# A change to a kernel

A Trainium2 kernel in Tile. Each change is traced through the code before it is run; then its result is given, and at the end why.

## The inputs

From the reference program:

~~~python
D_MODEL = 1024
BATCH = 1
SEQ = 256
DEPTH = 1
D_MIX = D_MODEL
ATT_WIDTH = D_MIX // 2
RET_WIDTH = D_MIX - ATT_WIDTH
ATT_HEADS = 8
ATT_KV_HEADS = 2
ATT_HEAD_DIM = ATT_WIDTH // ATT_HEADS
IDX_HEADS = 4
IDX_DIM = 64
TOPK_MAX = 256
Q_BLOCK = 128
RET_HEADS = 4
RET_HEAD_DIM = RET_WIDTH // RET_HEADS
RET_CHUNK = 128
ROPE_BASE = 10000.0
N_BUCKETS = 32
MAX_DISTANCE = 128
N_EXPERTS = 32
TOP_K = 4
D_FF = D_MODEL
SWIGLU_ALPHA = 1.702
SWIGLU_LIMIT = 7.0
MOE_BLOCK = 256
LN_EPS = 1e-5
DN_ALPHA = (2 * DEPTH) ** 0.25
DN_BETA = (8 * DEPTH) ** -0.25
IN_SPLITS = (ATT_WIDTH, ATT_KV_HEADS * ATT_HEAD_DIM, ATT_KV_HEADS * ATT_HEAD_DIM,
             IDX_HEADS * IDX_DIM, IDX_DIM, IDX_HEADS,
             RET_WIDTH, RET_WIDTH, RET_WIDTH, RET_WIDTH)
D_IN = sum(IN_SPLITS)
kernel_name = "dsa_retention_hybrid_moe_deepnorm"
_drawn_inputs = setup_inputs
def setup_inputs(seed: int = 0) -> dict:
    key = jax.random.key(seed)
    ks = jax.random.split(key, 20)
    f32 = jnp.float32
    D = D_MODEL
    nrm = lambda k, s: jax.random.normal(k, s, f32)
    col_scale = np.ones((D_IN,), np.float32)
    offs = np.concatenate([[0], np.cumsum(IN_SPLITS)])
    for j in (2, 8):
        col_scale[offs[j]:offs[j + 1]] = DN_BETA
    w_in = nrm(ks[3], (DEPTH, D, D_IN)) * D ** -0.5 * jnp.asarray(col_scale)
    return {
        "x": nrm(ks[0], (BATCH, SEQ, D)),
        "c": nrm(ks[1], (BATCH, D)),
        "rel_bias": nrm(ks[2], (N_BUCKETS, ATT_HEADS)) * 0.5,
        "w_ada": nrm(ks[4], (DEPTH, D, 6 * D)) * D ** -0.5 * 0.2,
        "b_ada": nrm(ks[5], (DEPTH, 6 * D)) * 0.01,
        "w_in": w_in,
        "ret_norm_g": 1.0 + 0.05 * nrm(ks[6], (DEPTH, RET_WIDTH)),
        "w_out": nrm(ks[7], (DEPTH, D_MIX, D)) * D_MIX ** -0.5 * DN_BETA,
        "ln1_g": 1.0 + 0.05 * nrm(ks[8], (DEPTH, D)),
        "ln1_b": 0.01 * nrm(ks[9], (DEPTH, D)),
        "w_router": nrm(ks[10], (DEPTH, D, N_EXPERTS)) * D ** -0.5,
        "b_router": 0.01 * nrm(ks[11], (DEPTH, N_EXPERTS)),
        "w_gate_up": nrm(ks[12], (DEPTH, N_EXPERTS, D, 2 * D_FF)) * D ** -0.5 * DN_BETA,
        "b_gate_up": 0.01 * nrm(ks[13], (DEPTH, N_EXPERTS, 2 * D_FF)),
        "w_down": nrm(ks[14], (DEPTH, N_EXPERTS, D_FF, D)) * D_FF ** -0.5 * DN_BETA,
        "b_down": 0.01 * nrm(ks[15], (DEPTH, N_EXPERTS, D)),
        "ln2_g": 1.0 + 0.05 * nrm(ks[16], (DEPTH, D)),
        "ln2_b": 0.01 * nrm(ks[17], (DEPTH, D)),
    }
def setup_inputs(seed=0):
    import zlib
    import numpy as np
    out = dict(_drawn_inputs(seed))
    spreads = {}
    factors = {'b_ada': 4.021,
     'ret_norm_g': 4.169,
     'ln1_b': 4.172,
     'b_router': 7.644,
     'b_gate_up': 25.749,
     'b_down': 8.0,
     'ln2_b': 5.761,
     'rel_bias': 2.757}
    for name, (base, spread) in spreads.items():
        noise = np.random.default_rng([zlib.crc32(name.encode()), seed]).standard_normal(out[name].shape)
        drawn = base * np.exp(spread * noise) if base else spread * noise
        out[name] = __import__('jax').numpy.asarray(drawn.astype(out[name].dtype))
    for name, factor in factors.items():
        out[name] = (out[name] * factor).astype(out[name].dtype)
    return out
~~~

## The kernel

This version passes the check below. Parts that the changes do not touch are left out, as marked.

~~~python
import math
from contextlib import ExitStack
import numpy as np
import concourse.bass as bass
import concourse.tile as tile
from concourse import mybir
F32 = mybir.dt.float32
F32R = mybir.dt.float32r
I32 = mybir.dt.int32
AF = mybir.ActivationFunctionType
OP = mybir.AluOpType
AX = mybir.AxisListType
SEQ, D, H = 256, 1024, 8
E, FF, CAP = 32, 1024, 64
LIMIT = CAP
NEG, PICKED, PAD = -1.0e30, -3.0e38, 3.0e38
ALPHA = 2.0 ** 0.25
EPS = 1e-5
RING = 6
DBG = None
MODS = 2
SPLIT = 192
def constants():
    f = np.float32
    i = np.arange(128)
    ident = np.eye(128, dtype=f)
    flip = ident[::-1].copy()
    below = (i[:, None] < i[None, :]).astype(f)
    acausal = np.where(i[None, :] > i[:, None], f(NEG), f(0))
    inv = (f(1.0) / (f(10000.0) ** (np.arange(0, 128, 2, dtype=f) / f(128)))).astype(f)
    ang = (np.arange(SEQ, dtype=f)[:, None] * inv[None, :]).astype(f).T
    cos = np.concatenate([np.cos(ang), np.cos(ang)]).astype(f)
    sin = np.concatenate([np.sin(ang), -np.sin(ang)]).astype(f)
    cst = np.concatenate([ident, flip, below, acausal, cos, sin], 1)
    u = 255 - np.arange(384)
    n = np.maximum(u, 0)
    nf = np.maximum(n, 1).astype(f)
    large = 16 + (np.log(nf / f(16)) / f(math.log(8.0)) * f(16)).astype(np.int32)
    bucket = np.where(n < 16, n, np.minimum(large, 31))
    hot = np.zeros((33, 384), f)
    hot[bucket, np.arange(384)] = 1
    hot[:, u < 0] = 0
    hot[32, u < 0] = 1
    lg = np.log(1.0 - 2.0 ** (-5.0 - np.arange(4)))
    dec = np.zeros((1, 4 * 384))
    for h in range(4):
        dec[0, h * 384:h * 384 + 256] = np.exp(lg[h] * np.arange(256)) * 128 ** -0.5
        dec[0, h * 384 + 256:(h + 1) * 384] = np.exp(-lg[h] * i)
    return {"cst": cst.astype(f), "hot": hot, "dec": dec.astype(f)}
def layer(ctx, tc, t, out):
    nc = tc.nc
    V, A, G, T = nc.vector, nc.scalar, nc.gpsimd, nc.tensor
    keep = ctx.enter_context(tc.tile_pool(name="keep", bufs=1))
    ring = ctx.enter_context(tc.tile_pool(name="ring", bufs=RING))
    psum = ctx.enter_context(tc.tile_pool(name="psum", bufs=2, space=bass.MemoryType.PSUM))
    dram = ctx.enter_context(tc.tile_pool(name="dram", bufs=1, space=bass.MemoryType.DRAM))
    pre = ExitStack()
    wk = pre.enter_context(tc.tile_pool(name="wk", bufs=1))
    def dbg(name, ap):
        if DBG is not None and name in DBG:
            nc.gpsimd.dma_start(out=DBG[name], in_=ap)
    def ps(tag, shape=(128, 512), name=None):
        return psum.tile(list(shape), F32, name=name or "ps_" + tag, tag=tag, bufs=4 if tag == "g" else 2)
    def mm(o, l, r, start=True, stop=True):
        T.matmul(o, l, r, start=start, stop=stop)
    def sb(name, *shape, pool=None, dt=F32, bufs=1, tag=None):
        return (pool or wk).tile(list(shape), dt, name=name, tag=tag or name, bufs=bufs)
    load = nc.sync.dma_start
    small = A.dma_start
    def spare(name, i, dt=F32):
        return ring.tile([128, 2048], dt, name=name, tag=f"x{i}", bufs=1)
    def rtile():
        return ring.tile([128, 2048], F32, name="w", tag="w", bufs=RING)
    scr7 = spare("scr7", 7).rearrange("p (i c) -> p i c", i=4)
    scr8, scr9, scr10 = spare("scr8", 8), spare("scr9", 9), spare("scr10", 10)
    scr6 = spare("scr6", 6)
    ident = sb("ident", 128, 128, pool=keep)
    small(out=ident, in_=t["cst"][:, 0:128])
    c8 = sb("c8", 8, 128)
    small(out=c8, in_=t["c"].rearrange("o (k p) -> (o k) p", p=128))
# ... lines 81 to 87 left out
    slots = sb("slots", 128, CAP, pool=keep)
    G.iota(slots, pattern=[[1, CAP]], base=1, channel_multiplier=0, allow_small_or_imprecise_dtypes=True)
    if LIMIT < CAP:
        G.memset(slots[:, LIMIT:], -1.0)
# ... lines 92 to 95 left out
    pc = ps("t")
    T.transpose(pc[:, 0:8], sg, ident[0:8, 0:8])
    cT = sb("cT", 128, 8, 32)
    V.tensor_copy(cT, pc[:, 0:8, None].to_broadcast([128, 8, 32]))
    mods, b_ada = {}, {}
    def mod_bias(part):
        b_ada[part] = sb("b_ada", 128, 512)
        G.memset(b_ada[part], 0.0)
        small(out=b_ada[part][0:128:32], in_=t["b_ada"][0, part * 2048:(part + 1) * 2048].rearrange("(a b) -> a b", b=512))
    def mod_step(part, k):
        if k == 0:
            mods[part] = ps("s", name="pm")
        pm = mods[part]
        w = rtile()
        load(out=w, in_=t["w_ada"][0, k * 128:(k + 1) * 128, part * 2048:(part + 1) * 2048])
        for j in range(4):
            mm(pm[32 * j:32 * j + 32], cT[:, k], w[:, j * 512:(j + 1) * 512], k == 0, k == 7)
    def mod_row(part):
        row = sb("modrow", 128, 512, pool=keep)
        V.tensor_add(row, mods[part], b_ada[part])
        return row
    def mod_cols(row, lo, n):
        pt = ps("t", (128, 4, 128), name="pmt")
        for b in range(4):
            T.transpose(pt[:, b], row[:, b * 128:(b + 1) * 128], ident)
        col = sb(f"mc{lo}{n}", 128, n, 4, bufs=2)
        V.tensor_copy(col, pt.rearrange("p b (j q) -> p j b q", q=32)[:, lo:lo + n, :, 0])
        return col
    def bcast_row(dst, row, j, add):
        pb = ps("t", name="pb")
        mm(pb, ident[:, 32 * j:32 * j + 1].to_broadcast([128, 128]), row)
        V.tensor_scalar(dst, pb, add, None, op0=OP.add)
    mod_bias(0)
# ... lines 129 to 132 left out
    fd = dram.tile([8, 384], F32, name="fd")
    nc.gpsimd.dma_start(out=fd, in_=f8)
    hank = sb("hank", 128, H, 256, tag="k8a")
    fap = fd[:]
    nc.gpsimd.dma_start(out=hank, in_=bass.AP(tensor=fap.tensor, offset=fap.offset, ap=[[1, 128], [384, H], [1, 256]]))
    dec = scr9[0:1, 0:1536]
    small(out=dec, in_=t["dec"])
# ... lines 140 to 156 left out
    pb = ps("t")
    T.transpose(pb[:, 0:16], ln8, ident[0:16, 0:16])
    A.activation(lnc, pb[:, 0:16], AF.Copy)
    cst = sb("cst", 128, 896)
# ... lines 161 to 171 left out
    for b in range(8):
        if b % 2 == 0:
            xT.append(ps("g", (128, 2, 256), name="xT"))
        for s in range(2):
            T.transpose(xT[b // 2][:, b % 2, s * 128:(s + 1) * 128], xn[s][:, b * 128:(b + 1) * 128], ident)
    bias = sb("bias", 128, H, 256, pool=keep, tag="nn")
    for h in range(0, H, 2):
        pb = ps("t", (128, 2, 256), name="pbias")
        mm(pb, flip, hank[:, h:h + 2])
        A.activation(bias[:, h:h + 2], pb, AF.Copy)
    row = mod_row(0)
    ca = mod_cols(row, 0, 4)
    sha = ca[:, 0:2].rearrange("p a b -> p (a b)")
    sc1 = sb("sc1", 128, 8)
    V.tensor_scalar(sc1, ca[:, 2:4].rearrange("p a b -> p (a b)"), 1.0, None, op0=OP.add)
    hh = spare("hh", 0, F32R).rearrange("p (k t) -> p k t", k=8)
    hl = spare("hl", 1, F32R).rearrange("p (k t) -> p k t", k=8)
    for b in range(8):
        src = xT[b // 2][:, b % 2]
        if b % 2 == 0:
            f2 = sb("hfull", 128, 2, 256, bufs=2, tag="zT")
        f = f2[:, b % 2]
        A.activation(f, src, AF.Identity, bias=sha[:, b:b + 1], scale=sc1[:, b:b + 1])
        V.tensor_copy(hh[:, b], f)
        V.tensor_sub(hl[:, b], f, hh[:, b].bitcast(F32))
    queue = [(p, k) for p in (1, 2) for k in range(8)]
    def mod_next(n=1):
        for p, k in queue[:n]:
            mod_step(p, k)
        del queue[:n]
    nsplit = [0]
    def split(w, views):
        i = nsplit[0]
        nsplit[0] += 1
        hi = spare("whi", 2 + 2 * (i % 2), F32R)
        lo = spare("wlo", 3 + 2 * (i % 2), F32R)
        for src, dst in views:
            A.activation(dst(hi), src, AF.Copy)
            (G if i % 4 == 3 and i < 13 else V).tensor_tensor(dst(lo), src, dst(hi).bitcast(F32), op=OP.subtract)
        return hi, lo
    def w_in(c0, n):
        w = rtile()
        wv = w[:, 0:8 * n].rearrange("p (k c) -> p k c", k=8)
        load(out=wv, in_=t["w_in"][0, :, c0:c0 + n].rearrange("(k p) c -> p k c", p=128))
        hi, lo = split(w, [(w[:, 0:8 * n], lambda d: d[:, 0:8 * n])])
        return [d[:, 0:8 * n].rearrange("p (k c) -> p k c", k=8) for d in (hi, lo)]
    def w_in_q(r):
        w = rtile()
        wv = w.rearrange("p (k g c) -> p k g c", k=8, g=2)
        for g in range(2):
            load(out=wv[:, :, g], in_=t["w_in"][0, :, 256 * g + 64 * r:256 * g + 64 * r + 128]
                 .rearrange("(k p) c -> p k c", p=128))
        hi, lo = split(w, [(wv[:, :, :, 64 * b:64 * b + 64],
                            lambda d, b=b: d.rearrange("p (b k g c) -> p b k g c", b=2, k=8, g=2)[:, b])
                           for b in range(2)])
        return [d.rearrange("p (b k c) -> p b k c", b=2, k=8) for d in (hi, lo)]
    def proj_t(po, w, c0, m):
        hi, lo = w
        for k in range(8):
            mm(po, hi[:, k, c0:c0 + m], hh[:, k], k == 0, False)
            mm(po, hi[:, k, c0:c0 + m], hl[:, k], False, False)
        for k in range(8):
            mm(po, lo[:, k, c0:c0 + m], hh[:, k], False, k == 7)
    def proj_n(po, w, s):
        hi, lo = w
        ss = slice(s * 128, (s + 1) * 128)
        for k in range(8):
            mm(po, hh[:, k, ss], hi[:, k], k == 0, False)
            mm(po, hl[:, k, ss], hi[:, k], False, False)
        for k in range(8):
            mm(po, hh[:, k, ss], lo[:, k], False, k == 7)
    w = w_in(1024, 68)
    pk = ps("g")
# ... lines 245 to 258 left out
    for s in range(2):
        T.transpose(pw[:, 4 * s:4 * s + 4], wiT[:, s * 128:(s + 1) * 128], ident[0:4, 0:4])
    wi = sb("wi", 128, 8)
    V.tensor_scalar(wi, pw[:, 0:8], 0.0625, None, op0=OP.mult)
    score = []
    for s in range(2):
# ... lines 265 to 286 left out
        V.tensor_scalar(sc, sc, PICKED, NEG, op0=OP.not_equal, op1=OP.mult)
    qaT = sb("qaT", 128, 4, 256, tag="k4a")
    for r in range(0, 4, 2):
        hi, lo = w_in_q(r)
# ... lines 291 to 309 left out
        for b2 in range(2):
# ... lines 311 to 323 left out
    def softmax(s, r):
        n = 128 * (s + 1)
        for g in range(2):
# ... lines 327 to 345 left out
            for b in range(2):
                for k in range(s + 1):
                    T.transpose(pp[:, b, k * 128:(k + 1) * 128], lg[:, b, k * 128:(k + 1) * 128], ident)
            c0 = 0 if s == 0 else 128
            A.activation(pt_[g][:, r:r + 2, c0:c0 + n], pp[:, :, 0:n], AF.Copy)
    qrT = rotary(rot[:, 0], 1092, 0)
# ... lines 352 to 376 left out
    for r in range(0, 4, 2):
        po = ps("g", (128, 2, 256), name="po")
        for b in range(2):
            for g in range(2):
                o = po[64 * g:64 * g + 64, b]
                mm(o, va[:, 0, 64 * g:64 * g + 64], pt_[g][:, r + b, 0:256], True, False)
                mm(o[:, 128:256], va[:, 1, 64 * g:64 * g + 64], pt_[g][:, r + b, 256:384], False, True)
        pos.append(po)
    at = scr9[:, 0:1536].rearrange("p (h c) -> p h c", h=4)
# ... lines 386 to 395 left out
    def cat(k, src):
        A.activation(ch[:, k:k + 2], src, AF.Copy)
        V.tensor_sub(cl[:, k:k + 2], src, ch[:, k:k + 2].bitcast(F32))
# ... lines 399 to 401 left out
    for s in range(2):
        po = ps("g", (128, 4, 128), name="po")
        for h in range(4):
            mm(po[:, h], at[:, h, s * 128:(s + 1) * 128], vr[:, 0, h * 128:(h + 1) * 128], True, s == 0)
            if s:
                mm(po[:, h], at[:, h, 256:384], vr[:, 1, h * 128:(h + 1) * 128], False, True)
        st = sb("st", 128, 4, 6, bufs=2)
        mv = sb("mv", 128, 4, 2, bufs=2)
        for h in range(4):
            V.bn_stats(st[:, h], po[:, h])
            V.bn_aggr(mv[:, h], st[:, h])
        sd = sb("sd", 128, 4, bufs=2)
        A.activation(sd, mv[:, :, 1], AF.Sqrt, bias=epsc)
        V.reciprocal(sd, sd)
        for h in range(4):
            V.tensor_scalar(rn[:, s, h * 128:(h + 1) * 128], po[:, h], mv[:, h, 0:1], sd[:, h:h + 1],
                            op0=OP.subtract, op1=OP.mult)
        V.tensor_mul(rn[:, s], rn[:, s], gr[:, s])
    nn = sb("nn", 128, 2, D, pool=keep, tag="nn")
# ... lines 421 to 433 left out
    for r in range(0, 4, 2):
        w = rtile()
        wv = w.rearrange("p (b c) -> p b c", b=2)
        for g in range(2):
# ... lines 438 to 440 left out
    for h in range(0, 4, 2):
        w = rtile()
        load(out=w.rearrange("p (b c) -> p b c", b=2), in_=t["w_out"][0, 512 + 128 * h:512 + 128 * (h + 2), :]
             .rearrange("(b p) c -> p b c", p=128))
# ... lines 445 to 461 left out
    w_ha = sb("w_ha", 128, 8, E)
    V.tensor_tensor(w_ha, w_rt, ha[:, :, None].to_broadcast([128, 8, E]), op=OP.mult)
    def out_proj(ks, s, j):
        ss, js = slice(s * 128, (s + 1) * 128), slice(j * 512, (j + 1) * 512)
        for k in ks:
            hi, lo = [d.rearrange("p (b c) -> p b c", b=2)[:, k % 2, js] for d in wos[k // 2]]
            mm(pz[s][j], ch[:, k, ss], hi, k == 0, False)
            mm(pz[s][j], cl[:, k, ss], hi, False, False)
            mm(pz[s][j], ch[:, k, ss], lo, False, k == 7)
    def out_all(k2):
        for s in range(2):
            for j in range(2):
                out_proj((2 * k2, 2 * k2 + 1), s, j)
    def split_wo(k2):
        wos.append(split(wo[k2], [(wo[k2], lambda d: d)]))
    pz = [[ps("g", name="pz") for _ in range(2)] for _ in range(2)]
    wos = []
# ... lines 479 to 481 left out
    for h in (0, 2):
        pp = ps("t", (128, 2, 256), name="pp")
        for b in range(2):
            for s in range(2):
                T.transpose(pp[:, b, s * 128:(s + 1) * 128], rn[:, s, (h + b) * 128:(h + b + 1) * 128], ident)
        cat(4 + h, pp)
    split_wo(2)
# ... lines 489 to 493 left out
    w_hb = sb("w_hb", 128, 8, E)
    V.tensor_tensor(w_hb, w_rt, hb[:, :, None].to_broadcast([128, 8, E]), op=OP.mult)
    V.tensor_reduce(part[:, 1], w_hb.rearrange("p k e -> p e k"), axis=AX.X, op=OP.add)
    pw = ps("s", (128, 2, 256), name="pw")
    mm(pw[:, 0, 0:E], ones, part[:, 0])
    mm(pw[:, 1, 0:E], ones, part[:, 1], True, False)
    mm(pw[:, 1, 0:E], ones[0:1, :], b_rt, False, True)
    sums = sb("sums", 128, 2, E)
    A.activation(sums, pw[:, :, 0:E], AF.Copy)
# ... lines 503 to 507 left out
    for s in range(2):
        st = sb("lst", 128, 2, 6, bufs=2)
        pr = ps("s")
        z = nn[:, s]
        for j in range(2):
            js = slice(j * 512, (j + 1) * 512)
            out_proj((6, 7), s, j)
            V.tensor_mul(z[:, js], pz[s][j], ga[:, js])
            V.scalar_tensor_tensor(z[:, js], xn[s][:, js], ALPHA, z[:, js], op0=OP.mult, op1=OP.add)
            pn = ps("t", (128, 4, 128), name="pn")
            for b in range(4):
                T.transpose(pn[:, b], z[:, j * 512 + b * 128:j * 512 + (b + 1) * 128], ident)
            zT = sb("zT", 128, 4, 128, bufs=2)
            A.activation(zT, pn, AF.Copy)
            V.bn_stats(st[:, j], z[:, js])
            for b in range(4):
                k = 4 * j + b
                mm(pr[:, 0:E], zT[:, b], w_ha[:, k], k == 0, k == 7)
        mv = sb("lmv", 128, 2, bufs=2)
        V.bn_aggr(mv, st)
        sd = sb("lsd", 128, 2, bufs=2)
        A.activation(sd[:, 0:1], mv[:, 1:2], AF.Sqrt, bias=epsc)
        V.reciprocal(sd[:, 0:1], sd[:, 0:1])
        V.tensor_scalar(sd[:, 1:2], mv[:, 0:1], -1.0, None, op0=OP.mult)
        lraw = sb("lraw", 128, E, bufs=2)
        V.scalar_tensor_tensor(lraw, sums[:, 0], sd[:, 1:2], pr[:, 0:E], op0=OP.mult, op1=OP.add)
        V.scalar_tensor_tensor(lgt[:, s, 4:36], lraw, sd[:, 0:1], sums[:, 1], op0=OP.mult, op1=OP.add)
        V.max(top[:, s], lgt[:, s])
        V.match_replace(rest[:, s], top[:, s], lgt[:, s], PICKED)
        V.tensor_scalar(msk[:, s], rest[:, s, 4:36], PICKED, None, op0=OP.is_equal)
        V.tensor_mul(sd[:, 1:2], sd[:, 0:1], sd[:, 1:2])
        A.activation(z, z, AF.Identity, bias=sd[:, 1:2], scale=sd[:, 0:1])
    dbg("nn", nn)
    prk = ps("s", (128, 2, 256), name="prk")
    mm(prk[:, 0, 0:E], below, msk[:, 0])
    mm(prk[:, 1, 0:E], ones, msk[:, 0], True, False)
    mm(prk[:, 1, 0:E], below, msk[:, 1], False, True)
    rk = sb("rk", 128, 2, E, pool=keep)
    V.scalar_tensor_tensor(rk, prk[:, :, 0:E], 1.0, msk, op0=OP.add, op1=OP.mult)
    gate = sb("gate", 128, 2, E, pool=keep)
    def finish_routing():
        nv0 = sb("nv0", 128, 2, pool=keep)
        den = sb("den", 128, 2, pool=keep)
        V.tensor_scalar(nv0, top[:, :, 4], -1.0, None, op0=OP.mult)
        for s in range(2):
            A.activation(gate[:, s], lgt[:, s, 4:36], AF.Exp, bias=nv0[:, s:s + 1], scale=1.0)
            V.scalar_tensor_tensor(gate[:, s], gate[:, s], 1.0, msk[:, s], op0=OP.mult, op1=OP.mult,
                                   accum_out=den[:, s:s + 1])
        V.reciprocal(den, den)
        for s in range(2):
            V.tensor_scalar(gate[:, s], gate[:, s], den[:, s:s + 1], None, op0=OP.mult)
        V.scalar_tensor_tensor(late, rk, float(LIMIT) + 0.5, gate, op0=OP.is_gt, op1=OP.mult)
        nc.gpsimd.dma_start(out=late_d.rearrange("(s p) e -> p s e", p=128), in_=late)
        most = sb("most", 128, 1, pool=keep)
        V.tensor_reduce(most, rk, axis=AX.XY, op=OP.max)
        pm = ps("s")
        T.transpose(pm[0:1, 0:128], most, ident)
        V.tensor_reduce(most[0:1], pm[0:1, 0:128], axis=AX.X, op=OP.max)
        V.tensor_scalar(over, most[0:1], float(LIMIT) + 0.5, None, op0=OP.is_gt)
    late = sb("late", 128, 2, E, pool=keep)
    late_d = dram.tile([256, E], F32, name="late_d")
    over = sb("over", 1, 1, pool=keep, dt=I32)
    gf = sb("gf", 128, D, pool=keep)
    pre.close()
    mk = ctx.enter_context(tc.tile_pool(name="mk", bufs=2))
    acc = mk.tile([128, 2, D], F32, name="acc", bufs=1)
    def half_row(r, i, j, scale):
        pb = ps("s", name="pb")
        mm(pb, ident[64:72, 64 + 2 * i + j:65 + 2 * i + j].to_broadcast([8, 128]), rows_[64:72])
        A.activation(r[:, j * 512:(j + 1) * 512], pb, AF.Copy, scale=scale)
    def rows(i, scale):
        r = mk.tile([128, D], F32, name="lnrow", tag="y", bufs=3)
        for j in range(2):
            half_row(r, i, j, scale)
        return r
    def residual():
        g, b = rows(0, ALPHA), rows(1, ALPHA)
        for s in range(2):
            G.tensor_mul(acc[:, s], nn[:, s], g)
            G.tensor_add(acc[:, s], acc[:, s], b)
    nslot = [0]
    def slot():
        i = nslot[0] % (RING + 11)
        nslot[0] += 1
        return rtile() if i < RING else spare("w", (0, 1, 8, 7, 9, 6, 10, 2, 3, 4, 5)[i - RING])
    def load_up(e):
        ws = []
        for k in range(8):
            w = slot()
            load(out=w, in_=t["w_gate_up"][0, e, k * 128:(k + 1) * 128, :])
            ws.append(w)
        return ws
    def load_down(e):
        ws = []
        for i in range(4):
            w = slot().rearrange("p (j c) -> p j c", j=2)
            load(out=w, in_=down_rows(e, i))
            ws.append(w)
        return ws
    def load_down_last(e):
        ws = [slot().rearrange("p (j c) -> p j c", j=2) for _ in range(4)]
        for c in range(2):
            cs = slice(c * 512, (c + 1) * 512)
            for i in range(4):
                for js in ((slice(0, 1), slice(1, 2)) if c == 1 and i == 3 else (slice(0, 2),)):
                    load(out=ws[i][:, js, cs], in_=down_rows(e, i)[:, js, cs])
        return ws
    def down_rows(e, i):
        return t["w_down"][0, e, i * 256:(i + 1) * 256, :].rearrange("(p j) c -> p j c", j=2)
    def dispatch(pair):
        e = 2 * pair
        oh = mk.tile([128, 2, 2, CAP], F32, name="oh")
# ... lines 620 to 622 left out
        xe = mk.tile([128, 8, 128], F32, name="xe")
        for b4 in range(0, 8, 4):
# ... lines 625 to 630 left out
            for b in range(4):
                i = b4 + b
                if b % 2 == 0:
                    V.tensor_scalar(xe[:, i], pg[:, b], ha[:, i:i + 1], hb[:, i:i + 1], op0=OP.mult, op1=OP.add)
                else:
                    A.activation(xe[:, i], pg[:, b], AF.Identity, bias=hb[:, i:i + 1], scale=ha[:, i:i + 1])
        return xe, oh
    def weigh(pair, oh):
        e = 2 * pair
        for s in range(2):
            V.tensor_tensor(oh[:, s], oh[:, s], gate[:, s, e:e + 2, None].to_broadcast([128, 2, CAP]), op=OP.mult)
        po = ps("t", name="pohT")
        for s in range(2):
            T.transpose(po[:, s * 128:(s + 1) * 128], oh[:, s].rearrange("p e c -> p (e c)"), ident)
        ohT = mk.tile([128, 256], F32, name="ohT")
        A.activation(ohT, po[:, 0:256], AF.Copy)
        return ohT
    def swiglu(act, pg, pu):
        g = mk.tile([128, 512], F32, name="sw_g")
        s = mk.tile([128, 512], F32, name="sw_s", bufs=1)
        u = mk.tile([128, 512], F32, name="sw_u")
        V.tensor_scalar(g, pg, 7.0, None, op0=OP.min)
        A.activation(s, g, AF.Sigmoid, scale=1.702)
        V.tensor_scalar(u, pu, 7.0, -7.0, op0=OP.min, op1=OP.max)
        V.tensor_mul(g, g, s)
        V.scalar_tensor_tensor(act, u, 1.0, g, op0=OP.add, op1=OP.mult)
    def up(e, xe, ws, between=()):
        pg, pu = ps("g", name="pgate"), ps("g", name="pup")
        x0 = (e % 2) * CAP
        for q, p_ in ((0, pg), (2, pu)):
            for c in range(2):
                r = 4 * e + q + c
                mm(p_[64 * c:64 * c + 64], ident[:, r:r + 1].to_broadcast([128, CAP]), b_gu, True, False)
        for k in range(8):
            w = ws[k]
            for q, p_ in ((0, pg), (2, pu)):
                for c in range(2):
                    mm(p_[64 * c:64 * c + 64], xe[:, k, x0:x0 + CAP], w[:, (q + c) * 512:(q + c + 1) * 512],
                       False, k == 7)
            if k in between:
                between[k]()
        act = mk.tile([128, 512], F32, name="act")
        swiglu(act, pg, pu)
        return act
    def act_t(act, aT):
        pa = ps("t", (128, 4, 128), name="pact")
        for i in range(2):
            for j in range(2):
                T.transpose(pa[:, 2 * i + j], act[:, 256 * i + j:256 * i + j + 255:2], ident)
        A.activation(aT, pa, AF.Copy)
        return aT
    def down_bias(py, e):
        for c in range(2):
            r = 2 * e + c
            mm(py[64 * c:64 * c + 64], ident[0:64, r:r + 1].to_broadcast([64, CAP]), b_dn, True, False)
    def down_part(py, aT, w, i):
        for j in range(2):
            a = aT[:, 2 * (i % 2) + j, 64 * (i // 2):64 * (i // 2) + 64]
            for c in range(2):
                mm(py[64 * c:64 * c + 64], a, w[:, j, c * 512:(c + 1) * 512], False, i == 3 and j == 1)
    def down_out(py, e, y):
        o = (e % 2) * CAP
        for c in range(2):
            V.tensor_mul(y[o:o + CAP, c], py[64 * c:64 * c + 64], gf[64 * c:64 * c + 64, c * 512:(c + 1) * 512])
    def down(e, act, y, ws):
        aT = act_t(act, mk.tile([128, 4, 128], F32, name="aT"))
        py = ps("s", name="py")
        down_bias(py, e)
        for i in range(4):
            down_part(py, aT, ws[i], i)
        down_out(py, e, y)
    def scatter(y, ohT):
        for s in range(2):
            for c in range(2):
                p_ = ps("s", name="psc")
                mm(p_, ohT[:, s * 128:(s + 1) * 128], y[:, c])
                o = acc[:, s, c * 512:(c + 1) * 512]
                V.tensor_add(o, o, p_)
    def overflow():
        with tc.For_i(0, E) as e:
            bgd = rows_[96:102]
            nc.sync.dma_start(out=bgd[0:4], in_=t["b_gate_up"][0, bass.ds(e, 1), :].rearrange("e (a b) -> (e a) b", b=512))
            nc.sync.dma_start(out=bgd[4:6], in_=t["b_down"][0, bass.ds(e, 1), :].rearrange("e (a b) -> (e a) b", b=512))
            gc = mk.tile([128, 2], F32, name="ov_gc", bufs=1)
            nc.sync.dma_start(out=gc, in_=late_d.rearrange("(s p) e -> p s e", p=128)[:, :, bass.ds(e, 1)]
                              .rearrange("p s e -> p (s e)"))
            for s in range(2):
                h2T = mk.tile([128, 8, 128], F32, name="h2T", tag="y", bufs=3)
                wt = spare("w", 9).rearrange("p (h c) -> p h c", h=2)
                for b4 in range(0, 8, 4):
                    pn = ps("t", (128, 4, 128), name="pn")
                    for b in range(4):
                        i = b4 + b
                        T.transpose(pn[:, b], nn[:, s, i * 128:(i + 1) * 128], ident)
                        V.tensor_scalar(h2T[:, i], pn[:, b], ha[:, i:i + 1], hb[:, i:i + 1], op0=OP.mult, op1=OP.add)
                p4 = [ps("g", name="ov_p") for _ in range(4)]
                for k in range(8):
                    for h in range(2):
                        w = wt[:, h]
                        nc.sync.dma_start(out=w, in_=t["w_gate_up"][0, bass.ds(e, 1), k * 128:(k + 1) * 128,
                                                                    h * 1024:(h + 1) * 1024].rearrange("e p c -> p (e c)"))
                        for q in range(2):
                            mm(p4[2 * h + q], h2T[:, k], w[:, q * 512:(q + 1) * 512], k == 0, False)
                for q in range(4):
                    mm(p4[q], ident[96:102, 96 + q:97 + q].to_broadcast([6, 128]), bgd, False, True)
                act = mk.tile([128, 2, 512], F32, name="ov_act", tag="y", bufs=3)
                aTs = mk.tile([128, 2, 4, 128], F32, name="ov_aT", tag="y", bufs=3)
                for c in range(2):
                    swiglu(act[:, c], p4[c], p4[2 + c])
                    act_t(act[:, c], aTs[:, c])
                py = [ps("s", name="py") for _ in range(2)]
                for i in range(4):
                    for j in range(2):
                        w = wt[:, j]
                        nc.sync.dma_start(out=w, in_=t["w_down"][0, bass.ds(e, 1), i * 256:(i + 1) * 256, :]
                                          .rearrange("e (p j) c -> p (e j) c", j=2)[:, j])
                        for c in range(2):
                            mm(py[c], aTs[:, i // 2, 2 * (i % 2) + j], w[:, c * 512:(c + 1) * 512],
                               i == 0 and j == 0, False)
                for c in range(2):
                    mm(py[c], ident[96:102, 100 + c:101 + c].to_broadcast([6, 128]), bgd, False, True)
                    tm = mk.tile([128, 512], F32, name="sw_g")
                    V.tensor_mul(tm, py[c], gf[:, c * 512:(c + 1) * 512])
                    o = acc[:, s, c * 512:(c + 1) * 512]
                    V.scalar_tensor_tensor(o, tm, gc[:, s:s + 1], o, op0=OP.mult, op1=OP.add)
    xe, oh = dispatch(0)
    for j in range(2):
        bcast_row(gf[:, j * 512:(j + 1) * 512], rowc, 2 + j, 1.0)
    finish_routing()
    ohT = weigh(0, oh)
    acts, ys = {}, {}
    for e in range(E - 1):
        wu = load_up(e)
        wd = load_down(e - 1) if e else None
        if e % 2 == 0:
            y = mk.tile([128, 2, 512], F32, name="y", bufs=3) if e < E - 2 else None
        acts[e] = up(e, xe, wu), y, ohT
        if e == 0:
            residual()
        if e % 2 == 1:
            xe, oh = dispatch(e // 2 + 1)
            ohT = weigh(e // 2 + 1, oh)
        if e:
            a, yp, op = acts.pop(e - 1)
            down(e - 1, a, yp, wd)
            if e % 2 == 0:
                scatter(yp, op)
    wu = load_up(E - 1)
    wd = load_down(E - 2)
    wl = load_down_last(E - 1)
    act, _, ohT = acts.pop(E - 2)
    r = nc.values_load(over[0:1, 0:1], min_val=0, max_val=1)
    with tc.If(r > 0):
        overflow()
    ctx.enter_context(tc.manual_schedule())
    st = [mk.tile([128, 2, 6], F32, name="fst") for _ in range(2)]
    mv = mk.tile([128, 2, 2], F32, name="fmv")
    sd = mk.tile([128, 2, 2], F32, name="fsd")
    qs = [slice(64 * q, 64 * q + 64) for q in range(2)]
    halves = [slice(0, 512), slice(512, 1024)]
    def quarter(c, q):
        return slice(c * 512 + q * 256, c * 512 + q * 256 + 256)
    def last_bias(c):
        py = ps("s", name="py")
        row = 2 * (E - 1) + c
        for q in range(2):
            mm(py[qs[q], 0:256], ident[0:64, row:row + 1].to_broadcast([64, CAP]), b_dn[:, quarter(0, q)], True, False)
        return py
    def last_part(c, i):
        for j in range(2):
            for q in range(2):
                mm(pl[c][qs[q], 0:256], aT[1][:, 2 * (i % 2) + j, 64 * (i // 2):64 * (i // 2) + 64],
                   wl[i][:, j, quarter(c, q)], False, i == 3 and j == 1)
    def last_out(c):
        for q in range(2):
            V.tensor_mul(y[CAP:, c, quarter(0, q)], pl[c][qs[q], 0:256], gf[qs[q], quarter(c, q)])
    p1 = [[None] * 2, [None] * 2]
    def x1_acc(s, c):
        p1[s][c] = ps("g", name="p1")
        mm(p1[s][c], ident, acc[:, s, halves[c]], True, False)
    def x1_scatter(s, c):
        mm(p1[s][c], ohT[:, s * 128:(s + 1) * 128], y[:, c], False, True)
        V.bn_stats(st[s][:, c], p1[s][c])
    def norm(s, c, lo=0, hi=512):
        o, cs = acc[:, s, c * 512 + lo:c * 512 + hi], slice(c * 512 + lo, c * 512 + hi)
        V.scalar_tensor_tensor(o, p1[s][c][:, lo:hi], mv[:, s, 0:1], g2[:, cs], op0=OP.subtract, op1=OP.mult)
        V.scalar_tensor_tensor(o, o, sd[:, s, 0:1], b2[:, cs], op0=OP.mult, op1=OP.add)
    def norm_pool(s, c, lo=0, hi=512):
        o, cs = acc[:, s, c * 512 + lo:c * 512 + hi], slice(c * 512 + lo, c * 512 + hi)
        A.activation(o, p1[s][c][:, lo:hi], AF.Identity, bias=sd[:, s, 1:2], scale=sd[:, s, 0:1])
        G.tensor_mul(o, o, g2[:, cs])
        G.tensor_add(o, o, b2[:, cs])
    def spread(s):
        V.reciprocal(sd[:, s, 0:1], sd[:, s, 0:1])
        V.scalar_tensor_tensor(sd[:, s, 1:2], mv[:, s, 0:1], -1.0, sd[:, s, 0:1], op0=OP.mult, op1=OP.mult)
    def store(s, c, queue):
        queue.dma_start(out=out[0, s * 128:(s + 1) * 128, halves[c]], in_=acc[:, s, halves[c]])
    y = mk.tile([128, 2, 512], F32, name="y", bufs=3)
    g2, b2 = [mk.tile([128, D], F32, name="lnrow", tag="y", bufs=3) for _ in range(2)]
    aT = [mk.tile([128, 4, 128], F32, name="aT") for _ in range(2)]
    act_t(act, aT[0])
    act = up(E - 1, xe, wu, {1: lambda: half_row(g2, 2, 0, 1.0), 2: lambda: half_row(g2, 2, 1, 1.0),
                             3: lambda: half_row(b2, 3, 0, 1.0), 4: lambda: half_row(b2, 3, 1, 1.0),
                             5: lambda: x1_acc(0, 1), 6: lambda: x1_acc(1, 1)})
    py = ps("s", name="py")
    down_bias(py, E - 2)
    for i in range(4):
        down_part(py, aT[0], wd[i], i)
        if i == 0:
            act_t(act, aT[1])
        elif i < 3:
            x1_acc(i - 1, 0)
    down_out(py, E - 2, y)
    pl = [last_bias(0)]
    for i in range(4):
        last_part(0, i)
        if i == 2:
            pl.append(last_bias(1))
    last_out(0)
    last_part(1, 0)
    for s in range(2):
        x1_scatter(s, 0)
        last_part(1, 1 + s)
    last_part(1, 3)
    last_out(1)
    x1_scatter(0, 1)
    V.bn_aggr(mv[:, 0], st[0])
    A.activation(sd[:, 0, 0:1], mv[:, 0, 1:2], AF.Sqrt, bias=epsc)
    x1_scatter(1, 1)
    spread(0)
    norm_pool(0, 0)
    V.bn_aggr(mv[:, 1], st[1])
    A.activation(sd[:, 1, 0:1], mv[:, 1, 1:2], AF.Sqrt, bias=epsc)
    norm(0, 1)
    store(0, 1, nc.sync)
    spread(1)
    norm_pool(1, 0, 0, SPLIT)
    norm(1, 0, SPLIT)
    norm(1, 1)
    store(0, 0, nc.scalar)
    store(1, 0, nc.scalar)
    store(1, 1, nc.sync)
_INS = ["x", "c", "rel_bias", "w_ada", "b_ada", "w_in", "ret_norm_g", "w_out", "ln1_g", "ln1_b", "w_router",
        "b_router", "w_gate_up", "b_gate_up", "w_down", "b_down", "ln2_g", "ln2_b"]
def kernel(**inputs):
    import concourse.bacc as bacc
    from concourse.bass_utils import run_bass_kernel_spmd
    nc = bacc.Bacc("TRN2", target_bir_lowering=False, num_devices=1)
    arrays = {f"in_{n}": np.ascontiguousarray(inputs[n]) for n in _INS}
    arrays.update({f"in_{n}": a for n, a in constants().items()})
    aps = {n[3:]: nc.dram_tensor(n, a.shape, mybir.dt.from_np(a.dtype), kind="ExternalInput").ap()
           for n, a in arrays.items()}
    out = nc.dram_tensor("out_0", (1, SEQ, D), F32, kind="ExternalOutput").ap()
    with tile.TileContext(nc) as tc:
        with ExitStack() as ctx:
            layer(ctx, tc, aps, out)
    r = run_bass_kernel_spmd(nc, [arrays], core_ids=[0])
    return r.results[0]["out_0"]
~~~

## The check

Each version is built for the chip and then run in the instruction-level simulator with its race detector on. The run must end, and the outputs must be finite and agree with the reference within bounds. A version can fail by a data race, a semaphore race, a deadlock, NaN or inf, wrong values, a read of memory that it has not written, or a refusal by the build. The simulator fills memory that was never written with NaN and refuses most reads of bytes that still belong to an earlier tile. Tile gives a tile its slot at its first write; tiles of one tag take their slots in the order in which the code first writes them, while other ready work may be reordered; a deadlock over slots is found when the kernel is built.

## Change 1, to the kernel above

~~~diff
--- before.py
+++ after.py
@@ -20,6 +20,7 @@
 DBG = None
 MODS = 2
 SPLIT = 192
+ROUNDS = 19
 def constants():
     f = np.float32
     i = np.arange(128)
@@ -587,9 +588,14 @@
             G.tensor_add(acc[:, s], acc[:, s], b)
     nslot = [0]
     def slot():
-        i = nslot[0] % (RING + 11)
+        i = nslot[0]
         nslot[0] += 1
-        return rtile() if i < RING else spare("w", (0, 1, 8, 7, 9, 6, 10, 2, 3, 4, 5)[i - RING])
+        order = ("w",) * RING + (0, 1, 8, 7, 9, 6, 10, 2, 3, 4, 5)
+        if i < ROUNDS * len(order):
+            x = order[i % len(order)]
+        else:
+            x = [x for x in order if x != 10][(i - ROUNDS * len(order)) % (len(order) - 1)]
+        return rtile() if x == "w" else spare("w", x)
     def load_up(e):
         ws = []
         for k in range(8):
@@ -654,7 +660,7 @@
         V.tensor_scalar(u, pu, 7.0, -7.0, op0=OP.min, op1=OP.max)
         V.tensor_mul(g, g, s)
         V.scalar_tensor_tensor(act, u, 1.0, g, op0=OP.add, op1=OP.mult)
-    def up(e, xe, ws, between=()):
+    def up(e, xe, ws):
         pg, pu = ps("g", name="pgate"), ps("g", name="pup")
         x0 = (e % 2) * CAP
         for q, p_ in ((0, pg), (2, pu)):
@@ -667,8 +673,6 @@
                 for c in range(2):
                     mm(p_[64 * c:64 * c + 64], xe[:, k, x0:x0 + CAP], w[:, (q + c) * 512:(q + c + 1) * 512],
                        False, k == 7)
-            if k in between:
-                between[k]()
         act = mk.tile([128, 512], F32, name="act")
         swiglu(act, pg, pu)
         return act
@@ -716,7 +720,7 @@
                               .rearrange("p s e -> p (s e)"))
             for s in range(2):
                 h2T = mk.tile([128, 8, 128], F32, name="h2T", tag="y", bufs=3)
-                wt = spare("w", 9).rearrange("p (h c) -> p h c", h=2)
+                wt = mk.tile([128, 2, 512], F32, name="ov_w", tag="y", bufs=3)
                 for b4 in range(0, 8, 4):
                     pn = ps("t", (128, 4, 128), name="pn")
                     for b in range(4):
@@ -725,28 +729,27 @@
                         V.tensor_scalar(h2T[:, i], pn[:, b], ha[:, i:i + 1], hb[:, i:i + 1], op0=OP.mult, op1=OP.add)
                 p4 = [ps("g", name="ov_p") for _ in range(4)]
                 for k in range(8):
-                    for h in range(2):
-                        w = wt[:, h]
+                    for q in range(4):
+                        w = wt[:, q % 2]
                         nc.sync.dma_start(out=w, in_=t["w_gate_up"][0, bass.ds(e, 1), k * 128:(k + 1) * 128,
-                                                                    h * 1024:(h + 1) * 1024].rearrange("e p c -> p (e c)"))
-                        for q in range(2):
-                            mm(p4[2 * h + q], h2T[:, k], w[:, q * 512:(q + 1) * 512], k == 0, False)
+                                                                    q * 512:(q + 1) * 512].rearrange("e p c -> p (e c)"))
+                        mm(p4[q], h2T[:, k], w, k == 0, False)
                 for q in range(4):
                     mm(p4[q], ident[96:102, 96 + q:97 + q].to_broadcast([6, 128]), bgd, False, True)
                 act = mk.tile([128, 2, 512], F32, name="ov_act", tag="y", bufs=3)
-                aTs = mk.tile([128, 2, 4, 128], F32, name="ov_aT", tag="y", bufs=3)
                 for c in range(2):
                     swiglu(act[:, c], p4[c], p4[2 + c])
-                    act_t(act[:, c], aTs[:, c])
+                    act_t(act[:, c], act[:, c].rearrange("p (i c) -> p i c", i=4))
                 py = [ps("s", name="py") for _ in range(2)]
                 for i in range(4):
                     for j in range(2):
-                        w = wt[:, j]
-                        nc.sync.dma_start(out=w, in_=t["w_down"][0, bass.ds(e, 1), i * 256:(i + 1) * 256, :]
-                                          .rearrange("e (p j) c -> p (e j) c", j=2)[:, j])
+                        a = act[:, i // 2, 128 * (2 * (i % 2) + j):128 * (2 * (i % 2) + j) + 128]
                         for c in range(2):
-                            mm(py[c], aTs[:, i // 2, 2 * (i % 2) + j], w[:, c * 512:(c + 1) * 512],
-                               i == 0 and j == 0, False)
+                            w = wt[:, c]
+                            nc.sync.dma_start(out=w, in_=t["w_down"][0, bass.ds(e, 1), i * 256:(i + 1) * 256,
+                                                                     c * 512:(c + 1) * 512]
+                                              .rearrange("e (p j) c -> p (e j) c", j=2)[:, j])
+                            mm(py[c], a, w, i == 0 and j == 0, False)
                 for c in range(2):
                     mm(py[c], ident[96:102, 100 + c:101 + c].to_broadcast([6, 128]), bgd, False, True)
                     tm = mk.tile([128, 512], F32, name="sw_g")
@@ -760,6 +763,11 @@
     ohT = weigh(0, oh)
     acts, ys = {}, {}
     for e in range(E - 1):
+        if e == E - 4:
+            ln2 = spare("ln2", 10).rearrange("p (i c) -> p i c", i=2)
+            g2, b2 = ln2[:, 0], ln2[:, 1]
+            for i in range(4):
+                half_row(ln2[:, i // 2], 2 + i // 2, i % 2, 1.0)
         wu = load_up(e)
         wd = load_down(e - 1) if e else None
         if e % 2 == 0:
@@ -804,20 +812,27 @@
     def last_out(c):
         for q in range(2):
             V.tensor_mul(y[CAP:, c, quarter(0, q)], pl[c][qs[q], 0:256], gf[qs[q], quarter(c, q)])
-    p1 = [[None] * 2, [None] * 2]
-    def x1_acc(s, c):
-        p1[s][c] = ps("g", name="p1")
-        mm(p1[s][c], ident, acc[:, s, halves[c]], True, False)
+    p1 = [None, None]
+    def x1(s, c):
+        return p1[s] if c else acc[:, s, halves[0]]
+    def x1_acc(s):
+        p1[s] = ps("g", name="p1")
+        mm(p1[s], ident, acc[:, s, halves[1]], True, False)
     def x1_scatter(s, c):
-        mm(p1[s][c], ohT[:, s * 128:(s + 1) * 128], y[:, c], False, True)
-        V.bn_stats(st[s][:, c], p1[s][c])
+        if c:
+            mm(p1[s], ohT[:, s * 128:(s + 1) * 128], y[:, 1], False, True)
+        else:
+            p0 = ps("g", name="p0")
+            mm(p0, ohT[:, s * 128:(s + 1) * 128], y[:, 0])
+            V.tensor_add(x1(s, 0), x1(s, 0), p0)
+        V.bn_stats(st[s][:, c], x1(s, c))
     def norm(s, c, lo=0, hi=512):
         o, cs = acc[:, s, c * 512 + lo:c * 512 + hi], slice(c * 512 + lo, c * 512 + hi)
-        V.scalar_tensor_tensor(o, p1[s][c][:, lo:hi], mv[:, s, 0:1], g2[:, cs], op0=OP.subtract, op1=OP.mult)
+        V.scalar_tensor_tensor(o, x1(s, c)[:, lo:hi], mv[:, s, 0:1], g2[:, cs], op0=OP.subtract, op1=OP.mult)
         V.scalar_tensor_tensor(o, o, sd[:, s, 0:1], b2[:, cs], op0=OP.mult, op1=OP.add)
     def norm_pool(s, c, lo=0, hi=512):
         o, cs = acc[:, s, c * 512 + lo:c * 512 + hi], slice(c * 512 + lo, c * 512 + hi)
-        A.activation(o, p1[s][c][:, lo:hi], AF.Identity, bias=sd[:, s, 1:2], scale=sd[:, s, 0:1])
+        A.activation(o, x1(s, c)[:, lo:hi], AF.Identity, bias=sd[:, s, 1:2], scale=sd[:, s, 0:1])
         G.tensor_mul(o, o, g2[:, cs])
         G.tensor_add(o, o, b2[:, cs])
     def spread(s):
@@ -826,12 +841,9 @@
     def store(s, c, queue):
         queue.dma_start(out=out[0, s * 128:(s + 1) * 128, halves[c]], in_=acc[:, s, halves[c]])
     y = mk.tile([128, 2, 512], F32, name="y", bufs=3)
-    g2, b2 = [mk.tile([128, D], F32, name="lnrow", tag="y", bufs=3) for _ in range(2)]
     aT = [mk.tile([128, 4, 128], F32, name="aT") for _ in range(2)]
     act_t(act, aT[0])
-    act = up(E - 1, xe, wu, {1: lambda: half_row(g2, 2, 0, 1.0), 2: lambda: half_row(g2, 2, 1, 1.0),
-                             3: lambda: half_row(b2, 3, 0, 1.0), 4: lambda: half_row(b2, 3, 1, 1.0),
-                             5: lambda: x1_acc(0, 1), 6: lambda: x1_acc(1, 1)})
+    act = up(E - 1, xe, wu)
     py = ps("s", name="py")
     down_bias(py, E - 2)
     for i in range(4):
@@ -839,7 +851,7 @@
         if i == 0:
             act_t(act, aT[1])
         elif i < 3:
-            x1_acc(i - 1, 0)
+            x1_acc(i - 1)
     down_out(py, E - 2, y)
     pl = [last_bias(0)]
     for i in range(4):
@@ -865,11 +877,11 @@
     store(0, 1, nc.sync)
     spread(1)
     norm_pool(1, 0, 0, SPLIT)
-    norm(1, 0, SPLIT)
     norm(1, 1)
     store(0, 0, nc.scalar)
+    store(1, 1, nc.sync)
+    norm(1, 0, SPLIT)
     store(1, 0, nc.scalar)
-    store(1, 1, nc.sync)
 _INS = ["x", "c", "rel_bias", "w_ada", "b_ada", "w_in", "ret_norm_g", "w_out", "ln1_g", "ln1_b", "w_router",
         "b_router", "w_gate_up", "b_gate_up", "w_down", "b_down", "ln2_g", "ln2_b"]
 def kernel(**inputs):
~~~

### Trace

1. Hunks in order.
- `ROUNDS = 19`: new constant.
- `slot()`: the 17-entry order (six `w`, then x0, x1, x8, x7, x9, x6, x10, x2, x3, x4, x5) for calls below 323, then a 16-entry order without x10.
- `up`: the `between` hook goes.
- `overflow`: `wt` moves from x9 to tag `y`, [128, 2, 512]; weights come in 512-column pieces; `aTs` goes and the transposed activations return to `act`.
- Expert loop: at `e == 28`, `ln2` takes x10 and four `half_row` calls (PSUM tag `s`) fill `g2`, `b2`.
- Tail: `p1` keeps column half 1 only; half 0 goes through `p0` (tag `g`) into `acc`; `norm` and `norm_pool` read `x1(s, c)`.
- `g2`, `b2` leave tag `y`; `x1_acc` runs twice.
- The last `norm` and `store` calls are reordered.

2. Can a weight take x10 after `ln2` is written? Trip 0 makes calls 0 to 7, and trip e ≥ 1 starts at 8 + 12(e − 1): trip 1 at 8, trip 26 at 308, trip 27 at 320, trip 28 at 332. x10 is entry 12, so its last weight is call 18·17 + 12 = 318, in trip 26's `load_down(25)` (316 to 319), read by `down(25)` in that trip. From call 19·17 = 323 the list is `[x for x in order if x != 10]`. `ln2` is first written in trip 28 and holds x10 to the end.

3. Does the 16-entry ring deadlock? Call i uses entry (i − 323) mod 16. Calls 320 to 322 take x3, x4, x5 and 323 restarts at `w`. A trip holds 12 tiles, all read within the trip. The tail holds 16: 368 − 323 = 45, entry 13.
- `wu` 368 to 375: x3, x4, x5, five `w`.
- `wd` 376 to 379: `w`, x0, x1, x8.
- `wl` 380 to 383: x7, x9, x6, x2.

That is six `w` tiles for `RING = 6` and ten distinct spares. The previous holders are calls 352 to 367: `load_down(28)`, `load_up(30)`, `load_down(29)`, all read by the end of trip 30, before `tc.If`. Every slot is free in time. x9 now holds `wl[1]` across the `If`, and `overflow` no longer names x9.

4. Are three `y` slots enough in `overflow`? The last loop `y` comes from trip 28 and is released by `scatter` in trip 30, where `y` is `None`. The tail's `y` is first written by `down_out(py, E - 2, y)`, after the `If`. Inside, `h2T`, `wt` and `ov_act` are 4096 bytes a partition each and are written in that order: three tiles, `bufs=3`. For s = 1, `h2T` waits for the up matmuls of s = 0, `wt` for the last down matmul and `act` for the same. Each of those readers depends only on s = 0 tiles, so no cycle forms.

5. Are the overflow indices right? At k = 0: q = 0 loads columns 0:512 into `wt[:, 0]` for `p4[0]`, q = 1 loads 512:1024 into `wt[:, 1]`, q = 2 loads 1024:1536 into `wt[:, 0]` again. At k = 7, q = 3 loads 1536:2048 for `p4[3]`. This matches the old `2 * h + q`, and each bank starts at `k == 0`. The q = 2 load overwrites what the q = 0 matmul reads; both go through tile `wt`, whose write-after-read dependency Tile turns into a semaphore. In the down part, i = 0, j = 0 reads `act[:, 0, 0:128]` and i = 3, j = 1 reads `act[:, 1, 384:512]`, the old `aTs[:, 0, 0]` and `aTs[:, 1, 3]`. `wt[:, c]` receives rows i·256 + 2p + j, columns of half c, for `py[c]`. The mapping is preserved.

6. Is the in-place `act_t` safe? Four `T.transpose` calls read `act[:, c]` into `pa`, and `A.activation(aT, pa, AF.Copy)` reads all four parts of `pa`. The copy therefore depends on every transpose before it overwrites their source. The loop body now has 48 dynamic DMAs per s against 24; the Trainium skill does not say what limit that meets, and each uses the same `bass.ds(e, 1)` with static offsets. This is kept as a small build risk.

7. Is `ln2` filled correctly? `half_row(ln2[:, i // 2], 2 + i // 2, i % 2, 1.0)` gives (g2, 2, 0), (g2, 2, 1), (b2, 3, 0), (b2, 3, 1), selector columns 68 to 71 of `ident[64:72]`, and covers all 2048 columns. The writer of `rows_[64:72]` is left out; `overflow` writes only `rows_[96:102]`. Each `pb` of tag `s` is released by its copy, and the first copy needs x10, freed by `down(25)` two trips earlier. ScalarE reading PSUM and writing fp32 SBUF is legal.

8. Do the four `g` banks suffice in the tail? First writes: `pg`, `pu`, `p1[0]` (i = 1), `p1[1]` (i = 2), then `p0` twice. The first four fill the banks. Each `p0` takes a bank of `pg` or `pu`, released by `swiglu`, which precedes `act_t(act, aT[1])` in the code. The removed `between` calls carried only the old writes of `g2`, `b2` and `p1[s][1]`, now made in steps 7 and 9.

9. Are the sums right? Half 1: `mm(p1[s], ident, acc[:, s, halves[1]], True, False)` opens the group after the `If`, and `mm(p1[s], ohT..., y[:, 1], False, True)` adds after `last_out(1)`. The Trainium skill, "PSUM — Partial Sum Buffer", warns that another group's first matmul in the same bank clears the written bits. `p1[s]` stays live in its own bank until `norm(s, 1)`, so none lands there. Half 0: `p0` is a single start-and-stop matmul on `y[:, 0]`, whose rows 0:64 come from `down_out` and rows 64:128 from `last_out(0)`, both earlier. `V.tensor_add(x1(s, 0), x1(s, 0), p0)` has one PSUM input, which that page allows. `bn_stats` then reads 512 SBUF columns just written on the same engine. The Trainium skill, "VectorE: DVE Perf Modes", states that such a read needs a semaphore, and Tile supplies it from the dependency on `acc`; the manual section contains no hand-written waits.

10. Are the in-place norms ordered and disjoint? `norm_pool(0, 0)` reads and writes `acc[:, 0, 0:512]`, with bias and scale from `spread(0)`, which descends from both `bn_stats`. `norm_pool(1, 0, 0, SPLIT)` covers columns 0:192 and `norm(1, 0, SPLIT)` 192:512: `x1(1, 0)[:, 192:512]` is exactly `o`, so each column is normalised once. Both SBUF inputs, `acc` and `g2`, start at partition 0. GpSimd touches only SBUF. `norm(s, 1)` overwrites half 1 from `p1[s]`, which depends on the matmul that read it. Each `store` follows all the writers of its half; `store(1, 0)` comes after `norm(1, 0, SPLIT)`.

11. Weighing. No space grows, no tag runs short of slots, and every new read has an earlier writer under the same name. The riskiest new access is the write of `ln2` into x10 and its long life beside a ring that is completely full across the `If`. It is closed by `if i < ROUNDS * len(order)`, which ends weight use of x10 at call 318, and by the move of `wt` off x9. What remains is the possible build limit of step 6. The forecast is that this version builds, runs and agrees with the reference.

Verdict before the run: it passes the check (chance of passing: 85 in 100).

### Result

The version passed the check.

## Why change 1 passed

A near version deadlocked:

~~~text
DeadlockException: Deadlock detected!
Tile pgate_5506 (needed by I-5508, InstMatmult from kernel.py::66) is waiting for a slot of tag 'g' of pool 'psum' (bufs=4); all of that tag's slots are held by pgate_5259, pgate_5370, pup_5260, pup_5371.
Tile w_5240 (needed by I-5241, InstDMACopy from kernel.py::603) is waiting for a slot of tag 'x10' of pool 'ring' (bufs=1); all of that tag's slots are held by ln2_5221.
Tile w_5362 (needed by I-5363, InstDMACopy from kernel.py::610) is waiting for a slot of tag 'x2' of pool 'ring' (bufs=1); all of that tag's slots are held by w_5242.
[cut]
~~~

From that version to this one:

~~~diff
--- before.py
+++ after.py
@@ -21,5 +21,5 @@
 MODS = 2
 SPLIT = 192
-ROUNDS = 20
+ROUNDS = 19
 def constants():
     f = np.float32
~~~

The place that could most easily break is x10. From trip 28, `ln2 = spare("ln2", 10)` holds that one-slot tag until the last `norm`, so no weight tile may ask for x10 afterwards. The line that keeps this right is `if i < ROUNDS * len(order)` with `ROUNDS = 19`: the 17-entry order ends at call 322, and the last x10 weight is call 318, in trip 26.

With `ROUNDS = 20` the order runs to call 339. Call 335 = 19·17 + 12 takes x10; it is the fourth tile of `load_up(28)` (332 to 339), written after `ln2`. The message shows it: `w_5240` waits for tag `x10`, held by `ln2_5221`. `ln2` is released only after the final norms, which need expert 28's matmuls, which need that weight.

The other lines likely follow. `w_5242` is likely call 336, on x2, unread until those matmuls run; `w_5362` is then likely call 352, the next x2 (340 + 12). The four `g` slots are likely held by experts 28 and 29.

The rule comes from the code and the message: a tag with `bufs=1` serves one live tile, and a writer waits for the holder's release. Tile finds this deadlock while building, so no program reaches a chip. The simulator pass settles nothing about the chip.

The trace in hindsight. Step 2 decided it: the last x10 weight is call 318, the shorter order starts at 323, and `ln2` is written in trip 28, which starts at 332. Step 11 named that line. The pass settles step 6's doubt: the build accepts 48 dynamic weight DMAs per `s`. Step 7 rested on the left-out writer of `rows_[64:72]`, and step 9 assumed that Tile still supplies semaphores under `tc.manual_schedule()`; the clean run supports both in the simulator. No message shows that `tc.If(r > 0)` was taken, so steps 5 and 6 on overflow values and ordering count as not run.

To carry over. When a change takes a `bufs=1` tag out of a rotating weight order for a long-lived tile, count the allocation calls trip by trip and check that the last rotating use of that tag comes before the new tile's first write. Then check that the shorter order still holds the largest set of tiles live together.
